# A change to a kernel

A Trainium2 kernel in Tile. Each change is traced through the code before it is run; then its result is given, and at the end why.

## The inputs

From the reference program:

~~~python
D_MODEL = 1024
BATCH = 1
SEQ = 1024
DEPTH = 1
GRID_W = 64
CTX_LEN = 256
N_MIXERS = 2
CONV_WIDTH = 3
GLA_HEADS = 4
GLA_DK_TOT = D_MODEL // 2
GLA_DV_TOT = D_MODEL
GLA_DK = GLA_DK_TOT // GLA_HEADS
GLA_DV = GLA_DV_TOT // GLA_HEADS
GLA_GATE_RANK = 16
GLA_TAU = 16.0
GLA_CHUNK = 64
D_FF = -(-8 * D_MODEL // (3 * 256)) * 256
N_ADA = 6
EPS = 1e-6
kernel_name = "hybrid_conv_gla_diffusion_trunk"
_drawn_inputs = setup_inputs
def setup_inputs(seed: int = 0) -> dict:
    key = jax.random.key(seed)
    ks = jax.random.split(key, 24)
    n_conv = (DEPTH + N_MIXERS - 1) // N_MIXERS
    n_gla = DEPTH // N_MIXERS
    nrm = lambda k, shape, s: jax.random.normal(k, shape, jnp.float32) * s
    d = D_MODEL
    return {
        "x": nrm(ks[0], (BATCH, SEQ, d), 1.0),
        "c": nrm(ks[1], (BATCH, d), 1.0),
        "ctx": nrm(ks[2], (BATCH, CTX_LEN, d), 1.0),
        "c_ctx": nrm(ks[3], (d,), 1.0),
        "ada_w": nrm(ks[4], (DEPTH, d, N_ADA * d), 0.5 * d ** -0.5),
        "ada_b": nrm(ks[5], (DEPTH, N_ADA * d), 0.01),
        "norm1_g": 1.0 + nrm(ks[6], (DEPTH, d), 0.02),
        "norm2_g": 1.0 + nrm(ks[7], (DEPTH, d), 0.02),
        "conv_w_in": nrm(ks[8], (n_conv, d, 3 * d), d ** -0.5),
        "conv_w": nrm(ks[9], (n_conv, CONV_WIDTH, d), CONV_WIDTH ** -0.5),
        "conv_w_out": nrm(ks[10], (n_conv, d, d), d ** -0.5),
        "gla_w_in": nrm(ks[11], (n_gla, d, 2 * GLA_DK_TOT + 2 * GLA_DV_TOT), d ** -0.5),
        "gla_b_r": nrm(ks[12], (n_gla, GLA_DV_TOT), 0.01),
        "gla_w_a1": nrm(ks[13], (n_gla, 2, d, GLA_GATE_RANK), d ** -0.5),
        "gla_w_a2": nrm(ks[14], (n_gla, 2, GLA_GATE_RANK, GLA_DK_TOT), GLA_GATE_RANK ** -0.5),
        "gla_b_a": nrm(ks[15], (n_gla, 2, GLA_DK_TOT), 0.01),
        "gla_norm_g": 1.0 + nrm(ks[16], (n_gla, GLA_DV), 0.02),
        "gla_w_out": nrm(ks[17], (n_gla, GLA_DV_TOT, d), GLA_DV_TOT ** -0.5),
        "ffn_w_in": nrm(ks[18], (DEPTH, d, 2 * D_FF), d ** -0.5),
        "ffn_w_out": nrm(ks[19], (DEPTH, D_FF, d), D_FF ** -0.5),
        "final_g": 1.0 + nrm(ks[20], (d,), 0.02),
    }
def setup_inputs(seed=0):
    import zlib
    import numpy as np
    out = dict(_drawn_inputs(seed))
    spreads = {}
    factors = {'ada_b': 3.418, 'norm1_g': 4.455, 'norm2_g': 34.029, 'final_g': 8.688}
    for name, (base, spread) in spreads.items():
        noise = np.random.default_rng([zlib.crc32(name.encode()), seed]).standard_normal(out[name].shape)
        drawn = base * np.exp(spread * noise) if base else spread * noise
        out[name] = __import__('jax').numpy.asarray(drawn.astype(out[name].dtype))
    for name, factor in factors.items():
        out[name] = (out[name] * factor).astype(out[name].dtype)
    return out
~~~

## The kernel

This version passes the check below. Parts that the changes do not touch are left out, as marked.

~~~python
import itertools
from contextlib import ExitStack, nullcontext
import concourse.bass as bass
import concourse.tile as tile
from concourse import mybir
from concourse.masks import make_identity
from concourse._compat import with_exitstack
F32 = mybir.dt.float32
F32R = mybir.dt.float32r
AF = mybir.ActivationFunctionType
ALU = mybir.AluOpType
ENG = mybir.EngineType
P = 128
H = 512
# ... lines 15 to 18 left out
def trunk_kernel(ctx: ExitStack, tc: tile.TileContext, x, c, ada_w, ada_b, norm1_g, norm2_g,
# ... lines 20 to 22 left out
    T, D = x.shape
# ... lines 24 to 119 left out
    class Ada:
# ... lines 121 to 131 left out
        def sums(self, *rows, scalar=False):
            for r in rows:
# ... lines 134 to 136 left out
                elif not self.begun:
# ... lines 138 to 158 left out
    class AdaRow:
# ... lines 160 to 162 left out
        def load(self, tile):
# ... lines 164 to 167 left out
            self.raw.append(raw)
# ... lines 169 to 173 left out
        def sums(self, n):
# ... lines 175 to 177 left out
            elif n == 2:
# ... lines 179 to 184 left out
                elif self.paired:
                    nc.gpsimd.dma_start(acc[low], acc[high], accum_op=ALU.add)
            elif self.first is not None:
                self.halves(self.first.acc)
            elif not self.paired:
                self.halves(self.acc)
        def halves(self, acc):
            self.parts = [sb.tile([P, H], F32R, name=f"{self.name}_{s}", tag="t2", bufs=6) for s in "hl"]
# ... lines 193 to 220 left out
        def row(self, to, bias=False):
# ... lines 222 to 247 left out
    def a_tiles(name, kp):
        A[name, kp] = [t_sr(f"A{name}{s}{kp}", [P, 2, H]) for s in "hl"]
# ... lines 250 to 311 left out
    def high0(k, vector=False):
        w0[k] = [(t_sr if k % 2 else t_wop)(f"w0{s}_{k}", [P, 7, P]) for s in "hl"]
# ... lines 314 to 324 left out
    def save_p1(pair, tile, later=False, vector=False):
        (nc.vector.tensor_copy if vector else nc.scalar.copy)(tile, xbank[pair])
        if later:
            p1_left.append((pair, tile))
# ... lines 329 to 346 left out
    class First:
# ... lines 348 to 353 left out
        def weights(self, half):
            self.w = [t_wop("wf%s%d_%d_%d" % ((s, half) + self.pair), [P, KH, P]) for s in "hl"]
            split(*self.w, self.raw[:, half * KH:(half + 1) * KH, :])
# ... lines 357 to 373 left out
    class Mixes:
        PLAN = (("P5", "S1"), ("P6", "S2"), ("P7", "S3"), ("P4", "22"), ("P3", "S4"))
        SUMS = {"P5": ("11", "12", "11"), "P6": ("11", "22", "11"), "P7": ("12", "22", "12"), "P4": ("21", "21", "11")}
# ... lines 377 to 395 left out
        def split(self, pname):
            w = self.w[pname] = [t_wop(f"B{pname}{s}_m{self.n}", [P, KH, 2 * P]) for s in "hl"]
# ... lines 398 to 408 left out
        def after(self, q, a):
# ... lines 410 to 420 left out
            elif q == 1:
                add(self.p1[:, a], ps, self.z5[a])
            elif q == 2:
# ... lines 424 to 429 left out
            elif q == 3:
# ... lines 431 to 464 left out
    class Pair:
        PLAN = {"P1": ("X", "11"), "P6": ("X", "S2"), "P7": ("X", "S3"), "P4": ("X", "22"), "P2": ("Y", "12"),
                "P5": ("Z", "S1"), "P3": ("Z", "S4")}
        def __init__(self, name, columns, where=t_wraw):
            self.name, self.w, self.banks, self.raw, self.done = name, {}, {}, [], []
            for j, src in enumerate(columns):
                raw = where(f"wr_{name}_{j}", [P, KD, P])
                self.last_load = nc.sync.dma_start(raw, src.rearrange("(k p) n -> p k n", p=P)).ins
                self.raw.append(raw)
            self.quarters = {f"{k + 1}{n + 1}": raw[:, k * KH:(k + 1) * KH, :] for n, raw in enumerate(self.raw)
                             for k in range(2)}
        RAW = {"P1": "11", "P2": "21", "P5": "11", "P3": "22", "P6": "22", "P7": "12", "P4": "21"}
        SUMS = {"P5": ("12", "11"), "P7": ("22", "12"), "P6": ("22", "11"), "P4": ("21", "22")}
        def sum(self, pname):
            b = self.quarters
            sub(b[self.RAW[pname]], *[b[q] for q in self.SUMS[pname]])
        def high(self, pname, tile=t_wop):
            w = self.w[pname] = tile(f"B{pname}_{self.name}", [P, 2, KH, P])
            nc.scalar.copy(w[:, 0], self.quarters[self.RAW[pname]])
        def low(self, pname):
            w = self.w[pname]
            sub(w[:, 1], self.quarters[self.RAW[pname]], f(w[:, 0]))
        def weight(self, pname):
            self.high(pname)
            self.low(pname)
        def weights(self):
            if "P5" not in self.w:
                self.sum("P5")
                self.weight("P5")
            self.weight("P3")
            self.sum("P7")
            self.sum("P6")
            self.weight("P6")
            self.weight("P7")
            self.sum("P4")
            self.weight("P4")
        def products(self, *names, between=()):
            for name in names:
                into, aname = self.PLAN[name]
                first = into not in self.banks
                if first:
                    self.banks[into] = bank(f"{into}_{self.name}")
                ps, w = self.banks[into], self.w[name]
                for kp in range(2):
                    for kk in range(2):
                        if 6 * kp + 3 * kk in between:
                            between[6 * kp + 3 * kk]()
                        for i, (wi, hi) in enumerate(TERMS):
                            mm = nc.tensor.matmul(ps, lhsT=w[:, wi, 2 * kp + kk, :], rhs=A[aname, kp][hi][:, kk, :],
                                                  start=(first and kp == 0 and kk == 0 and i == 0),
                                                  stop=(kp == 1 and kk == 1 and i == 2),
                                                  skip_group_check=not first)
                self.last_mm = mm.ins
                self.done.append(name)
                self.after(name, ps)
        def after(self, name, ps):
            if name == "P1":
                self.e = t4(f"e_{self.name}")
                self.p1, self.u2 = self.e[:, :H], self.e[:, H:]
                nc.scalar.copy(self.p1, ps)
            elif name == "P6":
                nc.scalar.copy(self.u2, ps)
            elif name == "P7":
                self.u3 = t2(f"u3_{self.name}")
                nc.scalar.copy(self.u3, ps)
                if "Z" in self.banks:
                    self.c22(self.banks["Z"], self.u3)
            elif name == "P5" and "P7" in self.done:
                self.c22(ps, self.u3)
            elif name == "P2":
                self.c11(ps, self.p1)
            elif name == "P4":
                self.c21(ps)
            elif name == "P3":
                self.c12(ps, self.u2)
                self.finish()
        def finish(self):
            pass
    def in_turn(pairs, count, between=None):
        prev, pairs = None, itertools.islice(pairs, count)
        for p in itertools.chain(pairs, [None]):
            started = p is not None and "X" in p.banks
            if p is not None:
                if started and "P6" not in p.w:
                    p.weights()
                p.products("P6" if started else "P1")
            if prev is not None:
                prev.products("P4", "P3")
                if between:
                    between(prev)
            if p is not None:
                count -= 1
                if "P6" not in p.w:
                    p.weights()
                for name in ("P2", "P6", "P5", "P7") if count else ("P6", "P2", "P7", "P5"):
                    if name not in p.done:
                        p.products(name)
            prev = p
    def operands(raw):
        s1 = [t_wraw(f"S1_{kp}", [P, 2, H]) for kp in range(2)]
        for kp in range(2):
            add(s1[kp], raw[1][kp], raw[1][kp + 2])
            operand("S1", kp, s1[kp])
        yield
        for kp in range(2):
            sub(s1[kp], s1[kp], raw[0][kp])
            operand("S2", kp, s1[kp])
        yield
        for kp in range(2):
            sub(raw[1][kp], raw[0][kp], raw[1][kp])
            operand("S3", kp, raw[1][kp])
        yield
        for kp in range(2):
            sub(raw[0][kp + 2], raw[0][kp + 2], s1[kp])
            operand("S4", kp, raw[0][kp + 2])
        yield
    g_rows = [dram.tile([1, 1, D], F32, name=f"g{n}_row") for n in (1, 2)]
    rows3 = dram.tile([1, 2, D], F32, name="rows3")
    pieces = [(2, 1, 0, H), (2, 1, H, H)] + [(3, 2, d0, 2 * P) for d0 in range(0, D, 2 * P)]
    pending = []
    def start_piece(p, tile):
        with tc.issue_after(p.last_load):
            a = AdaRow(*pieces.pop(0))
            for n in range(KD // 2):
                a.load(tile)
            a.sums_of_rows()
        pending.append(a)
    x1d = dram.tile([T, D], F32, name="x1d")
    x1_ss = cst.tile([P, 2 * NT], F32, name="x1_ss")
    h2 = [[None] * KH, [None] * KH]
    xr = {}
    def h2_pair(t):
        h, ts = t // TH, slice((t % TH) * P, (t % TH + 2) * P)
        for g in range(KH):
            ps = bank(f"x1T{t}_{g}")
            for i in range(2):
                for n in range(2):
                    k = 2 * g + i
                    nc.tensor.transpose(ps[:, (2 * i + n) * P:(2 * i + n + 1) * P], xr[t + n][:, k * P:(k + 1) * P], ident)
            if t % TH == 0:
                h2[h][g] = t_s(f"h2_{g}_{h}", [P, 2, H])
            for i in range(2):
                k = 2 * g + i
                o, src = h2[h][g][:, i, ts], ps[:, 2 * i * P:2 * (i + 1) * P]
                if i:
                    nc.scalar.activation(o, src, AF.Identity, scale=scale2[:, k:k + 1], bias=shift2[:, k:k + 1])
                else:
                    nc.vector.tensor_scalar(o, src, scale2[:, k:k + 1], shift2[:, k:k + 1], op0=ALU.mult, op1=ALU.add)
    rows3s = []
    def load_rows3():
        rows3s.append(t2("rows3s")[:2 * KD, :P])
        nc.sync.dma_start(rows3s[0], rows3.rearrange("o j (k p) -> (o j k) p", p=P))
    def columns2():
        rows, = rows3s
        ps = bank("cols3")
        nc.tensor.transpose(ps[:, :2 * KD], rows, ident[:2 * KD, :2 * KD])
        add(shift2, ps[:, :KD], ab[:, 3 * KD:4 * KD])
        add(scale2, ps[:, KD:2 * KD], ab1[:, 4 * KD:5 * KD])
        mul(scale2, scale2, g2c)
    order = [ft for i in range(FH) for ft in (i, i + FH)]
    class Gate(Pair):
        def __init__(self, ft, where=t_wraw):
            self.ft = ft
            super().__init__(f"f{ft}", [ffn_w_in[:, j * FF + ft * P:j * FF + (ft + 1) * P] for j in range(2)], where)
        def weights(self):
            super().weights()
            if self.ft == order[-1]:
                start_output()
# ... lines 633 to 650 left out
    def spill(p):
# ... lines 652 to 658 left out
        if i == FH - 1:
            sums_left.append(i)
# ... lines 661 to 673 left out
    with in_order(ENG.SP, ENG.DVE, ENG.Activation, ENG.PE):
# ... lines 675 to 680 left out
        def next_loads(k):
            if k < KD:
                ada.append(Ada(k, (5, 6, 7) if k == 1 else ()))
# ... lines 684 to 686 left out
            elif k == KD:
                xs.extend(Tokens(TH + i) for i in range(TH))
            elif k == KD + 1:
# ... lines 690 to 692 left out
            elif k == KD + 2:
# ... lines 694 to 726 left out
        ada_ps.append(bank("ada_ps"))
# ... lines 728 to 776 left out
        for k in range(KD):
# ... lines 778 to 784 left out
            for n, (pair, terms) in enumerate(orders[k]):
# ... lines 786 to 803 left out
                if last and n > 6:
# ... lines 805 to 807 left out
                    if n == 9:
                        more[0].weights(0)
# ... lines 810 to 828 left out
        def sum_of(name, kp):
# ... lines 830 to 833 left out
            elif name == "S2":
                sub(s1[kp], s1[kp], r11)
            elif name == "S3":
                sub(r21, r11, r21)
            elif name == "S4":
# ... lines 839 to 843 left out
        more[1].weights(0)
        copied(TH)
        more[0].products(0)
        more[2].weights(0)
# ... lines 848 to 852 left out
        more[3].weights(0)
# ... lines 854 to 857 left out
        more[4].weights(0)
# ... lines 859 to 863 left out
        more[0].weights(1)
# ... lines 865 to 872 left out
        more[1].weights(1)
        split_of("S1", 0)
        more[0].products(1)
        more[2].weights(1)
        sum_of("S1", 1)
        more[1].products(1)
        more[3].weights(1)
# ... lines 880 to 885 left out
        more[4].weights(1)
# ... lines 887 to 895 left out
        rows = [AdaRow(*p) for p in pieces]
        for r in (1, 3):
            rows[r].first, rows[r].paired, rows[r - 1].paired = rows[r - 1], True, True
        del pieces[:]
        ahead = [([], []) for _ in range(120)]
        items = [("S2", 1), (0, "P6"), (1, "P6"), ("S3", 0), ("S3", 1), (0, "P7"), (1, "P7"), ("22", 0), (0, "P4"),
                 ("S4", 0), ("S4", 1), (1, "P4"), (0, "P3"), (1, "P3")]
        at = dict(zip(range(len(items)), items))
        for n in range(2, 6):
            for q, p in enumerate(("P5", "P6", "P7", "P4", "P3")):
                at[10 * n + 2 * q - 6] = (n, p)
        before = ("S2", 0)
# ... lines 908 to 910 left out
        def split_item(i):
# ... lines 912 to 917 left out
            elif isinstance(item[0], str):
# ... lines 919 to 943 left out
        for r, (at_load, at_scale, at_sum) in enumerate(ROWS):
# ... lines 945 to 951 left out
            elif r in (3, 4):
# ... lines 953 to 963 left out
        def w_high(pname, name, kp):
            wop[pname, kp] = [t_sr(f"wo{s}_{pname}_{kp}", [P, 2, H]) for s in "hl"]
# ... lines 966 to 987 left out
        def v_high(pname, name, kp):
            vop[pname, kp] = [t_wop(f"v{s}_{pname}_{kp}", [P, 2, H]) for s in "hl"]
# ... lines 990 to 999 left out
        YPLAN = {"P1": "X", "P2": "Y", "P5": "Z", "P6": "X", "P7": "X", "P4": "X", "P3": "Z"}
        ybank, x1a, x1b, ss, rstd = {}, {}, {}, {}, {}
        L, R = slice(0, H), slice(H, D)
        def y_product(pname, j, between):
            into = YPLAN[pname]
            first = pname in ("P1", "P2", "P5", "P3")
# ... lines 1006 to 1037 left out
        def y_after(pname, j):
# ... lines 1039 to 1045 left out
            elif pname == "P2":
# ... lines 1047 to 1049 left out
            elif pname == "P5":
                x1b[j] = t_s(f"x1_{b}", [P, D])
                nc.scalar.copy(x1b[j][:, R], ps)
            elif pname == "P6":
                add(x1b[j][:, L], ps, x1b[j][:, R])
            elif pname == "P7":
                add(x1b[j][:, R], ps, x1b[j][:, R])
                nc.gpsimd.dma_start(x1b[j], x[b * P:(b + 1) * P, :], accum_op=ALU.add)
            elif pname == "P4":
# ... lines 1059 to 1076 left out
            add(wr["21", kp], wr["21", kp], wr["11", kp])
        def last_sum(kp):
            add(wr["12", kp], wr["12", kp], wr["21", kp])
        UNITS = {"w4": last_sum, "w2": next_sum, "vs": first_sum, "ws": second_sum, "c": w_scale, "wh": w_high, "wl": w_low, "vh": v_high, "vl": v_low, "w+": w_add, "v+": v_add,
                 "n": third, "w": w_load, "v": v_load}
        def at_step(t, *units):
            for u in units:
                (loads if u[0] in ("w", "v") else also)(t, lambda u=u: UNITS[u[0]](*u[1:]))
        Y0 = 60
        also(50, load_g1)
        at_step(51, ("w", "11", (t_wraw, t_wraw)))
        at_step(52, ("v", 0))
        at_step(54, ("w", "21", (t_wraw, t_wraw)))
        at_step(54, ("v", 1))
        at_step(56, ("w", "12", (t_s, t_s)))
        at_step(58, ("w", "22", (t4, t_s)))
        at_step(53, ("c", "11", 0), ("wh", "P1", "11", 0))
        at_step(54, ("c", "11", 1), ("wh", "P1", "11", 1))
        at_step(56, ("vh", "P1", "11", 0), ("wl", "P1", "11", 0))
        at_step(57, ("wl", "P1", "11", 1), ("vh", "P1", "11", 1))
        at_step(58, ("vl", "P1", "11", 0))
        at_step(59, ("vl", "P1", "11", 1), ("c", "12", 0), ("wh", "P2", "12", 0))
        also(Y0 + 17, lambda: rows[5].row(rows3))
        at_step(Y0, ("c", "12", 1), ("wl", "P2", "12", 0), ("wh", "P2", "12", 1), ("vh", "P2", "21", 0), ("wl", "P2", "12", 1), ("vh", "P2", "21", 1))
        at_step(Y0 + 1, ("c", "21", 0), ("vl", "P2", "21", 0), ("c", "22", 0))
        at_step(Y0 + 2, ("vl", "P2", "21", 1), ("vs", 0), ("vs", 1))
        at_step(Y0 + 3, ("c", "21", 1), ("ws", 0), ("wh", "P5", "21", 0))
        at_step(Y0 + 4, ("vh", "P5", "11", 0), ("vh", "P5", "11", 1), ("c", "22", 1), ("vl", "P5", "11", 0), ("v+", "11", "22", 0))
        at_step(Y0 + 5, ("vl", "P5", "11", 1), ("v+", "11", "22", 1), ("ws", 1), ("wh", "P5", "21", 1), ("wl", "P5", "21", 0))
        at_step(Y0 + 6, ("wl", "P5", "21", 1), ("w2", 0), ("wh", "P6", "21", 0))
        at_step(Y0 + 7, ("v+", "12", "22", 0), ("w2", 1), ("wh", "P6", "21", 1), ("wl", "P6", "21", 0))
        at_step(Y0 + 8, ("wl", "P6", "21", 1), ("vh", "P6", "11", 0), ("vh", "P6", "11", 1), ("v+", "12", "22", 1))
        at_step(Y0 + 9, ("vl", "P6", "11", 0), ("w4", 0), ("vl", "P6", "11", 1))
        at_step(Y0 + 10, ("w4", 1), ("n", 0), ("v+", "21", "11", 0), ("wh", "P7", "21", 0))
        at_step(Y0 + 11, ("n", 1), ("wh", "P7", "21", 1), ("wl", "P7", "21", 0), ("v+", "21", "11", 1))
        at_step(Y0 + 12, ("wl", "P7", "21", 1), ("vh", "P7", "12", 0), ("vl", "P7", "12", 0))
        at_step(Y0 + 13, ("vh", "P7", "12", 1), ("wh", "P4", "22", 0), ("vl", "P7", "12", 1))
        at_step(Y0 + 14, ("wh", "P4", "22", 1), ("gh", 0, "P1", t_sr), ("wl", "P4", "22", 0), ("gl", 0, "P1"))
        at_step(Y0 + 15, ("wl", "P4", "22", 1), ("wh", "P3", "12", 0), ("wh", "P3", "12", 1))
        at_step(Y0 + 16, ("vh", "P4", "21", 0), ("wl", "P3", "12", 0), ("gh", 1, "P1", t_sr), ("vl", "P4", "21", 0))
        at_step(Y0 + 17, ("vh", "P4", "21", 1), ("wl", "P3", "12", 1), ("gl", 1, "P1"), ("vl", "P4", "21", 1), ("gh", 0, "P2", t_sr))
        at_step(Y0 + 18, ("gl", 0, "P2"), ("gh", 1, "P2", t_sr), ("gh", 2, "P1", t_sr), ("gl", 1, "P2"))
        at_step(Y0 + 19, ("gl", 2, "P1"), ("gh", 2, "P2", t_sr), ("gl", 2, "P2"))
        at_step(Y0 + 20, ("vh", "P3", "22", 0), ("vl", "P3", "22", 0))
        at_step(Y0 + 21, ("vh", "P3", "22", 1), ("vl", "P3", "22", 1))
        at_step(Y0 + 25, ("gs", 0, "P5"), ("gh", 0, "P5", t_sr))
        at_step(Y0 + 26, ("gl", 0, "P5"), ("gs", 1, "P5"), ("gh", 1, "P5", t_sr))
        at_step(Y0 + 27, ("gl", 1, "P5"))
        at_step(Y0 + 28, ("gs", 2, "P5"), ("gh", 2, "P5", t_sr))
        at_step(Y0 + 29, ("gl", 2, "P5"))
        loads(Y0 + 20, load_rows3)
        also(Y0 + 23, columns2)
        gates = []
        for n, t in ((0, 9), (1, 12), (2, 14)):
            loads(Y0 + t, lambda n=n: gates.append(Gate(order[n], t_s if n == 2 else t_wraw)))
        s2 = [None] * 2
        def h_sum(name, kp):
            r11, r12, r21, r22 = h2[0][kp], h2[0][kp + 2], h2[1][kp], h2[1][kp + 2]
            if name == "S1":
                s2[kp] = t_s(f"S1_{kp}f", [P, 2, H])
                add(s2[kp], r21, r22)
            elif name == "S2":
                sub(s2[kp], s2[kp], r11)
            elif name == "S3":
                sub(r21, r11, r21)
            else:
                sub(r12, r12, s2[kp])
        def h_raw(name, kp):
            return {"11": h2[0][kp], "12": h2[0][kp + 2], "22": h2[1][kp + 2], "S1": s2[kp], "S2": s2[kp],
                    "S3": h2[1][kp], "S4": h2[0][kp + 2]}[name]
        def h_high(name, kp):
            nc.scalar.copy(a_tiles(name, kp)[0], h_raw(name, kp))
        def h_low(name, kp):
            hi, lo = A[name, kp]
            sub(lo, h_raw(name, kp), f(hi))
        UNITS.update({"gs": lambda n, p: gates[n].sum(p), "gh": lambda n, p, *tile: gates[n].high(p, *tile),
                      "gl": lambda n, p: gates[n].low(p), "hs": h_sum, "hh": h_high, "hl": h_low,
                      "x": lambda t, vector=False: scaled_x1(t, (x1b if t >= TH else x1a)[t % TH], vector), "m": h2_pair, "q": right_squares})
        F0 = Y0 + 28
        for j in range(2 * TH):
# ... lines 1157 to 1165 stand in the diff
        at_step(F0 + 3, ("gl", 0, "P6"), ("hs", "S1", 0), ("hh", "S1", 0), ("hs", "S1", 1), ("hh", "S1", 1))
        at_step(F0 + 4, ("hl", "S1", 0), ("hl", "S1", 1))
        at_step(F0 + 5, ("hs", "S2", 0), ("hh", "S2", 0), ("gs", 1, "P7"))
        at_step(F0 + 6, ("hs", "S2", 1), ("hh", "S2", 1), ("hl", "S2", 0))
        at_step(F0 + 7, ("gs", 1, "P6"), ("gh", 1, "P6"), ("hl", "S2", 1))
        at_step(F0 + 8, ("gl", 1, "P6"), ("gh", 0, "P7"))
        at_step(F0 + 9, ("hs", "S3", 0), ("hh", "S3", 0), ("hs", "S3", 1), ("hh", "S3", 1))
        at_step(F0 + 10, ("gl", 0, "P7"), ("hl", "S3", 0), ("gh", 1, "P7"), ("hl", "S3", 1), ("hh", "22", 0))
        at_step(F0 + 11, ("gl", 1, "P7"), ("gs", 0, "P4"), ("gh", 0, "P4"), ("hl", "22", 0), ("hh", "22", 1), ("gl", 0, "P4"))
        at_step(F0 + 12, ("hl", "22", 1), ("gs", 1, "P4"), ("gh", 1, "P4"), ("hs", "S4", 0), ("hh", "S4", 0))
        at_step(F0 + 13, ("gl", 1, "P4"), ("hs", "S4", 1), ("hh", "S4", 1))
        at_step(F0 + 14, ("hl", "S4", 0), ("hl", "S4", 1))
        FSTEPS = [(n, p) for p in ("P1", "P2", "P5") for n in range(3)] + [(n, p) for p in ("P6", "P7", "P4", "P3") for n in range(2)]
        YORDER = ("P1", "P2", "P5", "P6", "P7", "P4", "P3")
        order5 = [(n, q) for q in range(5) for n in range(2)] + [(n, q) for n in range(2, 6) for q in range(5)]
        for t in range(F0 + len(FSTEPS)):
            for unit in ahead[t][0]:
                unit()
            sum_item(t)
            split_item(t - 1)
            for unit in ahead[t][1]:
                unit()
            between = {mid[t][0]: lambda t=t: UNITS[mid[t][1]](*mid[t][2:])} if t in mid else {}
            if t < Y0:
                n, q = order5[t // 2]
                ms[n].product(q, t % 2)
                ms[n].after(q, t % 2)
            elif t < F0:
                pname, j = YORDER[(t - Y0) // TH], (t - Y0) % TH
                y_product(pname, j, between)
                y_after(pname, j)
            else:
                n, pname = FSTEPS[t - F0]
                gates[n].products(pname, between=between)
                if pname == "P3":
# ... lines 1201 to 1214 stand in the diff
            queued.append(nc.sync.dma_start(o, src).ins)
    ksteps = [(k, min(2, FH - k)) for k in range(0, FH, 2)]
    wq = {"11": (0, 0), "12": (0, 1), "21": (1, 0), "22": (1, 1)}
    tchain, raw11 = {}, {}
    def wsource(pname, k, n):
        def part(name, where=t_wraw):
            o = where(f"w3_{pname}_{name}_{k}", [P, 2, H])
            kh, nh = wq[name]
            r0 = (kh * FH + k) * P
            load(o[:, :n], ffn_w_out[r0:r0 + n * P, nh * H:(nh + 1) * H].rearrange("(k p) n -> p k n", p=P))
            return o[:, :n]
        if pname == "P1":
            raw11[k] = part("11")
            return raw11[k]
        if pname == "P2":
            o = part("21")
            sub(tchain[k], o, tchain[k])
            return o
        if pname == "P3":
            return part("22")
        if pname == "P7":
            o = part("22")
            sub(o, o, part("12"))
            return o
        if pname == "T1":
            tchain[k] = part("12", t_s)
            sub(tchain[k], tchain[k], raw11.pop(k))
        elif pname == "P6":
            sub(tchain[k], part("22"), tchain[k])
        return tchain[k]
    PRODUCTS = {"P1": "11", "P5": "S1", "P6": "S2", "P2": "12", "P7": "S3", "P3": "S4", "P4": "22"}
    def weights3(pname, k, n):
        wr = wsource(pname, k, n)
        wt = t_sr if pname == "P4" and k >= 8 else t_wop
        hi, lo = [wt(f"w3{s}_{pname}_{k}", [P, 2, H])[:, :n] for s in "hl"]
        nc.scalar.copy(hi, wr)
        return hi, lo, wr
    def tokens3(pname, k, n):
        hi, lo = [t_sr(f"a3{s}_{pname}_{k}", [P, 2, H])[:, :n] for s in "hl"]
        load(f(lo), ad[PRODUCTS[pname]][k:k + n].rearrange("k p t -> p k t"))
        nc.scalar.copy(hi, f(lo))
        return hi, lo, f(lo)
    def low3(hi, lo, raw):
        return sub(lo, raw, f(hi))
    def later_gate(ft):
        p = Gate(ft)
        for pname in ("P1", "P2"):
            p.weight(pname)
        return p
    early = {}
    def start_output():
        for k, n in ksteps[:2]:
            early[k] = tokens3("P1", k, n), weights3("P1", k, n)
            for operand3 in early[k]:
                low3(*operand3)
    in_turn(itertools.chain(three[2:], map(later_gate, order[3:])), NF - 2, between_gates)
    top, bot = [None] * TH, [None] * TH
    L, R = slice(0, H), slice(H, D)
    def x1_part(t, name, cols, tile):
        x1 = tile(f"{name}{t}", [P, cols.stop - cols.start])
        load(x1, x1d[t * P:(t + 1) * P, cols])
        return x1
    def residual_part(t, z, to, x1, cols):
        mul(to, z, g2[:, cols])
        add(to, to, x1)
        i = 2 * t + (cols is R)
        nc.scalar.activation(x1, to, AF.Square, accum_out=parts[:, i:i + 1])
    parts = cst.tile([P, 2 * NT], F32, name="parts")
    x1b = [None] * TH
    def top_left(t):
        zl = top[t][:, L]
        residual_part(t, zl, zl, x1_part(t, "x1l", L, t2), L)
        mul(zl, zl, fg[:, L])
    def rstd_sum(t):
        s = tiny(f"z{t}_ss")
        nc.vector.tensor_scalar(s, parts[:, 2 * t:2 * t + 1], parts[:, 2 * t + 1:2 * t + 2], D * EPS,
                                op0=ALU.add, op1=ALU.add)
        return rsqrt(s, f"z{t}", root_of(s, f"z{t}"))
    def root_of(s, name, **plus):
        q = tiny(f"{name}_q")
# ... lines 1295 to 1302 left out
    def epilogue(pname, t, z):
# ... lines 1304 to 1306 left out
        elif pname == "P5":
            bot[t] = t_s(f"bot{t}", [P, D])
            nc.scalar.copy(bot[t][:, R], z)
        elif pname == "P6":
            nc.scalar.copy(top[t][:, R], z)
        elif pname == "P2":
# ... lines 1313 to 1316 left out
        elif pname == "P7":
# ... lines 1318 to 1325 left out
        elif pname == "P3":
# ... lines 1327 to 1343 left out
    class LastTile:
# ... lines 1345 to 1360 left out
        def weights(self, hi, lo, scaled):
            c = self.columns(1)
            split(hi[:, :, c], lo[:, :, c], scaled)
# ... lines 1364 to 1394 left out
    def scaled_weights(k, raw):
# ... lines 1396 to 1399 left out
        scaled.append(scaled_weights.tile[:, i % 2, :n, :])
# ... lines 1401 to 1404 left out
    for pname in PRODUCTS:
        into_x = pname in ("P1", "P6", "P7", "P4")
# ... lines 1407 to 1411 left out
        final = pname == "P4"
# ... lines 1413 to 1418 left out
        def steps(t, k, to=None, cols=slice(None)):
# ... lines 1420 to 1428 left out
        for k, n in ksteps:
            ops.append(early.pop(k, None) or (tokens3(pname, k, n), weights3(pname, k, n)))
# ... lines 1431 to 1454 left out
        if final:
            scale = [epilogue(pname, t, zs[t]) for t in range(group)]
            with tc.issue_after(last_low.ins):
                for (_, (hi, lo, _)), raw in zip(ops, scaled):
                    last.weights(hi, lo, raw)
                last.split_x1()
            for i in range(2):
                with tc.issue_after(mm):
# ... lines 1463 to 1467 left out
                if i == 0:
                    for unit in scale[:-1]:
                        unit()
                    with tc.issue_after(square.ins):
# ... lines 1472 to 1477 left out
def kernel(**inputs):
# ... lines 1479 to 1485 left out
    for name in _INS:
        a = _np.ascontiguousarray(inputs[name])
        arrays[f"in_{name}_dram"] = a
        args.append(nc.dram_tensor(f"in_{name}_dram", a.shape, _mybir.dt.from_np(a.dtype), kind="ExternalInput").ap())
    for i, (shape, dtype) in enumerate(_OUTS):
        dt = _mybir.dt.from_np(_np.dtype(dtype))
        args.append(nc.dram_tensor(f"out_{i}_dram", shape, dt, kind="ExternalOutput").ap())
# ... lines 1493 to 1497 left out
~~~

## The check

Each version is built for the chip and then run in the instruction-level simulator with its race detector on. The run must end, and the outputs must be finite and agree with the reference within bounds. A version can fail by a data race, a semaphore race, a deadlock, NaN or inf, wrong values, a read of memory that it has not written, or a refusal by the build. The simulator fills memory that was never written with NaN and refuses most reads of bytes that still belong to an earlier tile. Tile gives a tile its slot at its first write; tiles of one tag take their slots in the order in which the code first writes them, while other ready work may be reordered; a deadlock over slots is found when the kernel is built.

## Change 1, to the kernel above

~~~diff
--- before.py
+++ after.py
@@ -1157,9 +1157,9 @@
             ahead[Y0 + 22 + j][1].insert(0, lambda j=j: UNITS["x"](j, True))
         for j in range(TH):
             at_step(Y0 + 21 + j, ("q", j))
-        mid = {Y0 + 24: (6, "m", 0), Y0 + 25: (9, "m", 2), F0: (3, "m", 4), F0 + 2: (9, "m", 6)}
-        at_step(Y0 + 26, ("hh", "11", 0), ("hh", "11", 1), ("hl", "11", 0))
-        at_step(Y0 + 27, ("hl", "11", 1), ("gh", 0, "P3"), ("gh", 1, "P3"), ("gl", 0, "P3"))
+        mid = {Y0 + 25: (0, "m", 0), Y0 + 26: (6, "m", 2), F0: (9, "m", 4), F0 + 2: (9, "m", 6)}
+        at_step(Y0 + 26, ("hh", "11", 0), ("hh", "11", 1))
+        at_step(Y0 + 27, ("hl", "11", 0), ("hl", "11", 1), ("gh", 0, "P3"), ("gh", 1, "P3"), ("gl", 0, "P3"))
         at_step(F0, ("hh", "12", 0), ("gl", 1, "P3"), ("hh", "12", 1))
         at_step(F0 + 1, ("hl", "12", 0), ("hl", "12", 1))
         at_step(F0 + 2, ("gs", 0, "P7"), ("gs", 0, "P6"), ("gh", 0, "P6"))
@@ -1201,14 +1201,16 @@
                     spill(gates[n])
     two, three = gates[:2], gates
     pieces += [(5, 1, 0, H), (5, 1, H, H)]
+    waited = []
     def between_gates(p):
         spill(p)
         if pending:
             with tc.issue_after(p.last_mm):
                 if any(pending[0].fold(g_rows[1]) for _ in range(2)):
                     pending.pop()
-        elif pieces:
+        elif pieces and waited:
             start_piece(p, t_wraw)
+        waited.append(p)
     queued = []
     def load(o, src):
         with tc.issue_after(queued[-1]) if queued else nullcontext():
~~~

### Trace

1. The diff, in order.
 - `mid`: `h2_pair(0)` moves from step Y0+24 (index 6) to Y0+25 (index 0). `h2_pair(2)` moves from Y0+25 (9) to Y0+26 (6). `h2_pair(4)` stays at F0, index 3 to 9. `h2_pair(6)` is unchanged. These touch banks `x1T{t}_{g}` and tiles `h2[h][g]`.
 - `("hl","11",0)` moves from Y0+26 to Y0+27. Both `("hh","11",kp)` stay at Y0+26.
 - `waited = []` is a new Python list.
 - `between_gates` starts a piece only when `waited` is non-empty, then appends `p`. This touches `AdaRow` loads through `t_wraw`.

2. Numbers: Y0 = 60, F0 = 88. With T = 1024 there are eight token tiles. The h2 tiles are `[P, 2, H]` with H = 512, so TH = 4 tiles fill one half. The steps of interest are 84, 85, 86, 87, 88 and 90. The `YORDER` index for 84 to 87 is 24//4 = 6, so they run P3 with j = 0 to 3.

3. Are the inputs of the moved `h2_pair` calls ready? The loop `ahead[Y0 + 22 + j][1].insert(0, ...)` emits `scaled_x1` for j = 0 at step 82 and j = 7 at 89. Pair 0 needs tiles 0 and 1 (steps 82, 83) and now runs at 85. Pair 2 needs 2 and 3 (84, 85) and runs at 86. Pair 4 needs 4 and 5 (86, 87) and runs at 88. `columns2` is booked for 83, before 85. The move later keeps all inputs ahead.

4. What does each pair write? `ts = slice((t % TH) * P, (t % TH + 2) * P)`. For t = 0 this is columns 0:256, and `if t % TH == 0` creates `h2[0][g]` at that point. For t = 2 it is columns 256:512 of the same four tiles. For t = 4 and 6 the same happens in `h2[1][g]`. Thus `h2[0][0]` is complete only after `h2_pair(2)`.

5. Who reads them first? `h_high("11", kp)` is `nc.scalar.copy(a_tiles(name, kp)[0], h_raw(name, kp))`, and `h_raw` returns `h2[0][kp]` entire, columns 0:512 of both k slices. Booked at step 86 for kp = 0 and 1.

6. Order inside step 86. The loop body runs `ahead[t][0]`, `sum_item(t)`, `split_item(t - 1)`, `ahead[t][1]`, then builds `between` and calls `y_product(pname, j, between)`. Every booked unit is written before anything in `between`. Before the change: pair 0 in step 84, pair 2 in step 85, `hh` at 86, so the copy followed both. After it: pair 0 in 85, `hh` at the head of 86, pair 2 inside the product of 86.

7. Could `also` book a unit one step later and close this? Its body is among the omitted lines. In the printed bookings `("q", j)` is booked at 81+j and `"x"` is put directly into `ahead[82+j][1]` at position 0. A one-step delay would put `q(0)` behind `x(0)` in step 82. Nothing printed supports a delay. The name `ahead[t]` and use of the same t agree with a booking in step t.

8. Consequence: tracing the copy at step 86 finds a writer only for columns 0:256. Columns 256:512 have no earlier write under this tile, so no dependency can make the copy wait; the later writes of pair 2 become write-after-read against it. The tile is drawn by `t_s`, which also supplies `x1_{b}` and gate raws, so its slot very likely held earlier tiles; otherwise the bytes are unwritten. Either is a refused or NaN read.

9. Would moving `("hl","11",0)` repair it? `sub(lo, h_raw(name, kp), f(hi))` at 87 follows pair 2 and reads complete raw data, but `hi` is already copied from the incomplete tile. The low part's timing suffices for its consumer: gate P1 starts at 88, after both low parts at 87.

10. Remaining operands. `hh "12"` at 88 reads `h2[0][2..3]`, complete after 86. `hs S1` at 91 reads `h2[1]`, complete after pair 6 in 90. Pair 4 at index 9 of step 88 uses `6 * kp + 3 * kk` = 9, a valid point in `Pair.products`. Index 0 in `y_product` depends on omitted lines; index 6 was already served there.

11. `between_gates`: first call has `waited` empty, so no piece starts; from the second call onward it is non-empty. `pieces` holds two entries, and with D_FF = 2816 there are 22 gate tiles and many calls, so both can still start. The delay alone gives no fault.

12. Weighing: the `hh "11"` copy is emitted before the write of half its source, on every schedule. The forecast is a read of unwritten or foreign bytes, ahead of any resulting NaN in an output. The remaining doubt is the hidden body of `also`.

Verdict before the run: it reads memory that it has not written, or goes out of bounds (chance of passing: 7 in 100).

### Result

The version read memory that it had not written, or went out of bounds.

~~~text
RuntimeError: Attempt to read data for sbuf tensor h2_0_0_3030 (id: 475) accessed memory that's potentially conflicting with
  - wo12_1_2327 (line 41, id: 365)
~~~

## Trying a fix

Steps 6 and 8 found it: `h2_0_0_3030` is the source of the `("hh", "11", 0)` copy, and `wo12_1_2327` is the earlier tile on its unwritten bytes. Booking both high copies at Y0+27, ahead of the low parts, supplies the missing order and keeps the new `mid`.

~~~diff
--- before.py
+++ after.py
@@ -1159,6 +1159,5 @@
             at_step(Y0 + 21 + j, ("q", j))
         mid = {Y0 + 25: (0, "m", 0), Y0 + 26: (6, "m", 2), F0: (9, "m", 4), F0 + 2: (9, "m", 6)}
-        at_step(Y0 + 26, ("hh", "11", 0), ("hh", "11", 1))
-        at_step(Y0 + 27, ("hl", "11", 0), ("hl", "11", 1), ("gh", 0, "P3"), ("gh", 1, "P3"), ("gl", 0, "P3"))
+        at_step(Y0 + 27, ("hh", "11", 0), ("hh", "11", 1), ("hl", "11", 0), ("hl", "11", 1), ("gh", 0, "P3"), ("gh", 1, "P3"), ("gl", 0, "P3"))
         at_step(F0, ("hh", "12", 0), ("gl", 1, "P3"), ("hh", "12", 1))
         at_step(F0 + 1, ("hl", "12", 0), ("hl", "12", 1))
~~~

Pair 2 is emitted inside step 86, so copies booked at 87 find writers for all 512 columns, and gate P1 at 88 still follows both parts. No printed `t_sr` tile is first written between the old and new places. What remains is a fault hidden behind the first: the later `x1T` banks, or the delayed row pieces in `between_gates`. The build already accepted their slots, so this weighs little. Chance of passing: 88 in 100.

The patched version passed the check.

The run confirms that the high copies at Y0+27, behind `h2_pair(2)`, close the fault; the patched version was not run on a chip. This cures it and keeps the new `mid` whole. It gives up issuing both copies ahead of the step 86 product. Booking `"m", 2` in step 85 again would also put the writer first, but would take back part of the change. No run tested the `waited` hunk alone.

## Why change 1 failed

A whole-tile read has to be issued after the last call that fills the tile; the check refuses most reads of bytes that still belong to an earlier tile. Before the change, `"m", 2` at Y0 + 25 protected the copy. By the code, a chip would copy stale bytes into the high part. `h_low` later subtracts it from complete data, cancelling part of the error, but the low part is no longer small. No run measured the output error.

The trace in hindsight. The forecast was right. Step 6 decided it, and steps 4 and 5 supply the arithmetic. Step 7 rested on the left-out body of `also`; the failing run supports booking in the same step. Step 8 left open whether the bytes were unwritten or another tile's; the message settles it as another tile's. Step 9 stopped at the wrong high part and did not follow the partial cancellation in `h_low`. Step 10's index 0 rested on the left-out `y_product`. The pass of the patched version, which keeps that index and the delayed pieces, agrees with steps 10 and 11.

To carry over. When a tile is filled by several scheduled calls and one of them is moved, check that the last filling call is still issued before the first whole-tile read, including the order of units and `between` calls inside a single step.
